# A change to a kernel

A Trainium2 kernel in raw Bass. Each change is traced through the code before it is run; then its result is given, and at the end why.

## The inputs

From the reference program:

~~~python
D_MODEL = 2048
BATCH = 1
SEQ = 512
DEPTH = 2
GRID_W = 64
CTX_LEN = 256
D_MIX = D_MODEL
D_CONV = D_MIX // 4
D_ATTN = D_MIX // 2
D_POOL = D_MIX // 4
N_HEADS = 8
V_DIM = D_ATTN // N_HEADS
QK_DIM = V_DIM // 2
ATTN_SCALE = QK_DIM ** -0.5
Q_BLOCK = 128
CONV_W = 3
POOL_WINDOWS = (2, 4, 8, 16)
N_POOL_GROUPS = 4
POOL_GROUP = D_POOL // N_POOL_GROUPS
ROPE_THETA = 10000.0
LN_EPS = 1e-5
RMS_EPS = 1e-5
DEEPNORM_ALPHA = (2 * DEPTH) ** 0.25
DEEPNORM_BETA = (8 * DEPTH) ** -0.25
SPLIT_SIZES = (D_CONV, D_CONV, D_CONV, D_CONV, D_ATTN, D_ATTN, D_ATTN, D_ATTN, D_POOL, D_POOL)
SPLIT_POINTS = tuple(int(s) for s in np.cumsum(SPLIT_SIZES)[:-1])
D_IN = sum(SPLIT_SIZES)
ATT_K_OFF = 4 * D_CONV + D_ATTN
ATT_V_END = 4 * D_CONV + 3 * D_ATTN
DEPTH_2 = 1
D_MIX_2 = D_MODEL
HEAD_DIM = 64
D_ATTN_2 = D_MIX_2 // 2
D_CONV_2 = D_MIX_2 - D_ATTN_2
N_Q_HEADS = D_ATTN_2 // HEAD_DIM
N_KV_HEADS = 4
GQA_GROUP = N_Q_HEADS // N_KV_HEADS
D_KV = N_KV_HEADS * HEAD_DIM
def setup_inputs(seed=0):
    out = dict(first_inputs(seed))
    for name, value in second_inputs(seed + 1).items():
        if name != "x":
            out[name + "_2"] = value
    return out
def setup_inputs(seed=0):
    import zlib
    import numpy as np
    out = dict(_drawn_inputs(seed))
    spreads = {}
    factors = {'ctx': 4.619,
     'b_mod': 6.473,
     'lam_q1': 8.0,
     'lam_k1': 8.0,
     'lam_q2': 8.0,
     'lam_k2': 8.0,
     'subln_g': 52.34,
     'pool_scale': 58.128,
     'sinks_2': 21.111,
     'rel_bias_2': 3.016}
    for name, (base, spread) in spreads.items():
        noise = np.random.default_rng([zlib.crc32(name.encode()), seed]).standard_normal(out[name].shape)
        drawn = base * np.exp(spread * noise) if base else spread * noise
        out[name] = __import__('jax').numpy.asarray(drawn.astype(out[name].dtype))
    for name, factor in factors.items():
        out[name] = (out[name] * factor).astype(out[name].dtype)
    return out
~~~

## The kernel

This version passes the check below. Parts that the changes do not touch are left out, as marked.

~~~python
import math
from contextlib import ExitStack
import numpy as np
import concourse.bass as bass
from concourse import mybir
F32 = mybir.dt.float32
F32R = mybir.dt.float32r
ALU = mybir.AluOpType
ACT = mybir.ActivationFunctionType
AX_X = mybir.AxisListType.X
P = 128
D = 2048
KT = D // P
SEQ, CTX = 512, 256
N_HEADS, QK = 8, 64
N_CONV, N_POOL = 4, 4
# ... lines 17 to 25 left out
MC = 256
# ... lines 27 to 62 left out
class At:
# ... lines 64 to 72 left out
    def odd(self):
# ... lines 74 to 76 left out
    def half(self):
# ... lines 78 to 84 left out
def build(nc, A, out):
    with ExitStack() as ctx:
# ... lines 87 to 107 left out
        ev = [sb(f"ev{n}", SEQ) for n in range(4)]
        evt = sb("evt", SEQ)
# ... lines 110 to 113 left out
        t1 = sb("t1", SEQ)
        t2 = sb("t2", SEQ)
# ... lines 116 to 120 left out
        edge = sb("edge", 4 * 16)
        lam = sb("lam", 2 * 8)
        sink = sb("sink", 16)
        small = sb("small", 32)
        assert MOD_TILES == 4
        acc = [psum(f"acc{n}", 512) for n in range(2)]
# ... lines 127 to 150 left out
        tile_done = sem("tile_done", 2)
        acc_free = sem("acc_free", 2)
# ... lines 153 to 167 left out
        dve_phase = sem("dve_phase")
# ... lines 169 to 171 left out
        pool_w_land = sem("pool_w_land")
        qk_ready = sem("qk_ready", 1)
        gate_used = sem("gate_used", 1)
# ... lines 175 to 185 left out
        y_done = sem("y_done", 1)
        vt_done = sem("vt_done", 1)
# ... lines 188 to 216 left out
        pool_done = sem("pool_done", 1)
# ... lines 218 to 220 left out
        def shown(s, n):
            n = (n if isinstance(n, At) else At(n)) + credits[id(s)]
            assert n.c > 0 or n.k, "a wait for nothing"
            return n.val
# ... lines 225 to 237 left out
        PASS = {"c": 0, "a": 1, "b": 2}
        TOK = {"c": CTX, "a": SEQ, "b": SEQ}
        N0 = {"c": 0, "a": 2 * N_HEADS, "b": 2 * N_HEADS + 4 * N_HEADS}
        H_AT = {"c.h": 0, "c.y": 16, "a.h": 32, "a.y": 48, "kv1": 64, "b.h": 80, "b.y": 96, "g.h": 112,
# ... lines 242 to 244 left out
        LN_AT = {"c": 0, "a": 16, "b": 32, "cln": 48, "g": 56}
        LN_NO = {"c": 0, "a": 1, "b": 2, "cln": 3, "g": 4}
        VT0 = {"c": 0, "a": 8, "kv1": 16, "b": 24, "kv2": 32}
        CONV0 = {"c": 0, "a": 4, "b": 8, "glu": 12}
        R_AT = {"c": 0, "a": 16, "b": 32, "g": 48}
        def after(phase):
            return DVE_PHASES.index(phase) + 1
        def j_at(phase, i, p=0):
            t = {n: t for n, _, t in STREAM}[phase]
            return At(TILE0[phase] + p, t, i)
        def a_at(phase, i, p=0):
            if phase == "pw":
                return At(TILE0["pw"] + p, 4, i)
            return j_at(phase, i, p) + (4 if phase == "out2" else 0)
        def chunk_at(phase, i, p=0):
# ... lines 260 to 262 left out
        def _(sp):
# ... lines 264 to 291 left out
            at = 0
# ... lines 293 to 297 left out
        def _(pool):
            def mods(phase, i, part=slice(None)):
# ... lines 300 to 302 left out
                for t in range(n * MOD_TILES)[part]:
# ... lines 304 to 306 left out
                    pool.dma_start(mraw[:, m.odd * 4 * MC:(m.odd + 1) * 4 * MC],
                                   A["wm"][bass.ds(i * (n * MOD_TILES) + (first * MOD_TILES + t), 1)])\
                        .then_inc(mraw_landed[m.odd], 16)
            def head_step(c):
                def step(i, attn=True):
                    if c + "head" in CHUNK0:
                        mods(c + "head", i)
                    if c == "c":
                        pool.wait_ge(qk_ready, shown(qk_ready, At(1, 1, i)))
# ... lines 316 to 326 left out
                    if attn:
                        pool.wait_ge(pv_done, shown(pv_done, At(8 * PASS[c], 1, i)))
# ... lines 329 to 332 left out
            def pool_weights(l, phase):
                pool.wait_ge(dve_phase, shown(dve_phase, after(phase)))
                pool.dma_start(work[:, POOLW:POOLW + 512], A["pool_w"][l]).then_inc(pool_w_land, 16)
# ... lines 336 to 346 left out
            def store(c, dst, count):
                pool.wait_ge(x_ready, shown(x_ready, count))
                pool.dma_start(dst, xy3[:, :, 0:TOK.get(c, SEQ)]).then_inc(x_st, 16)
# ... lines 350 to 359 left out
            pool.dma_start(bias_d[0:16 * P * 384].rearrange("(h q n) -> h q n", q=P, n=384),
                           evt[0:16, 0:384].unsqueeze(1).broadcast_to([16, P, 384])).then_inc(bias_st, 16)
            head_step("c")
            pool_weights(0, "chead")
            pool.wait_ge(dve_phase, shown(dve_phase, after("cpool")))
# ... lines 365 to 368 left out
            pool.wait_ge(k_st, shown(k_st, 16 * N_HEADS))
            pool.wait_ge(v_st, shown(v_st, 16 * N_HEADS))
            loop(pool, 0, 4, lambda i: mods("aconv", i))
            pool.wait_ge(dve_phase, shown(dve_phase, after("aconv")))
            head_step("a")
            pool_weights(0, "ahead")
            pool.wait_ge(dve_phase, shown(dve_phase, after("apool")))
            pool.dma_start(work[:, 0:KT * CTX].rearrange("p (k t) -> p k t", t=CTX), c1_d).then_inc(x_land, 16)
            residual("a", "aout", A["xT"])
            def kv1_store(i):
                pool.wait_ge(acc_free, shown(acc_free, a_at("kv1", i, 1) + 1))
                pool.sem_inc(pool_step, 1)
                pool.dma_start(k_ctx[1][bass.ds(i, 1)], kb[:, 0:CTX]).then_inc(k_st, 16)
                pool.wait_ge(vt_evac, shown(vt_evac, At(VT0["kv1"] + 1, 1, i)))
# ... lines 383 to 387 left out
            pool.wait_ge(k_st, shown(k_st, 2 * 16 * N_HEADS))
            pool.wait_ge(v_st, shown(v_st, 2 * 16 * N_HEADS))
            pool.wait_ge(x_st, shown(x_st, 32))
            pool.wait_ge(dve_phase, shown(dve_phase, after("bconv")))
            head_step("b")
            pool_weights(1, "bhead")
            pool.wait_ge(dve_phase, shown(dve_phase, after("bpool")))
# ... lines 395 to 397 left out
            pool.wait_ge(dve_phase, shown(dve_phase, after("kv2")))
# ... lines 399 to 406 left out
            pool.wait_ge(dve_phase, shown(dve_phase, after("pw")))
# ... lines 408 to 411 left out
        def _(act):
            def f(out, in_, func=ACT.Copy, **kw):
                return nc.scalar.activation(out, in_, func, **kw)
            def hi(j):
                act.wait_ge(raw_landed[j.odd], shown(raw_landed[j.odd], j.half.times(16) + 16))
                act.wait_ge(tile_done, shown(tile_done, j - 1))
                f(w_hi[:, j.odd * D:(j.odd + 1) * D], raw[:, j.odd * D:(j.odd + 1) * D]).then_inc(hi_done, 1)
# ... lines 419 to 425 left out
            def half_and_tanh(x, half, th):
                f(half, x, ACT.Copy, scale=0.5)
                return f(th, x, ACT.Tanh, scale=0.5)
            def conv(c):
                T, phase = TOK[c], c + "conv"
                def body(g):
                    for p in range(4):
                        j, a = j_at(phase, g, p), a_at(phase, g, p)
                        hi(j + 1)
                        x = acc[a.odd][:, 0:T]
                        if p == 0:
                            act.wait_ge(conv_done, shown(conv_done, At(CONV0[c], 1, g)))
                        act.wait_ge(tile_done, shown(tile_done, j + 1))
                        if p < 3:
                            f(ev[p][:, 0:T], x).then_inc(acc_free, 1)
                        else:
                            half_and_tanh(x, ev[3][:, 0:T], evt[:, 0:T]).then_inc(acc_free, 1)
                loop(act, 0, N_CONV, body)
            def heads(c):
                T, phase, h0 = TOK[c], c + "head", 8 * PASS[c]
                QT = T // P
                NK = T + (CTX if c != "c" else 0)
                def root(i):
                    act.wait_ge(var_ready, shown(var_ready, At(h0 - 1, 1, i)))
                    f(t2[:, 0:T], t2[:, 0:T], ACT.Sqrt).then_inc(sd_done, 1)
                def step(i, proj=True, attn=True, norm=True):
# ... lines 452 to 459 stand in the diff
                            for m in range(2):
                                e = f(maps[m][:, 0:NK], S[:, 1024 * m:1024 * m + NK], ACT.Exp,
                                      bias=small[:, m:m + 1], accum_out=small[:, 2 + m:3 + m])
                            e.then_inc(exp_done, 1)
                        if norm and p == 0:
                            root(i)
                        if proj:
                            x = acc[a.odd][:, 0:T]
                            if p == 0:
                                act.wait_ge(qk_ready, shown(qk_ready, At(h0, 1, i)))
                            if p == 2:
                                act.wait_ge(vt_done, shown(vt_done, At(VT0[c], 1, i)))
                            if p == 3:
                                act.wait_ge(gate_used, shown(gate_used, At(h0, 1, i)))
                            act.wait_ge(tile_done, shown(tile_done, j + 1))
                            if p == 0:
                                f(ev[0][:, 0:T], x, scale=QK ** -0.5).then_inc(acc_free, 1)
                            elif p < 3:
# ... lines 478 to 483 stand in the diff
                                act.wait_ge(pv_done, shown(pv_done, At(h0 - 1, 1, i)))
                            f(a_t[:, 0:NK // P * T].rearrange("p (k t) -> p k t", t=T)[:, :, P * p:P * (p + 1)],
                              S[:, 0:NK].rearrange("p (k q) -> p k q", q=P)).then_inc(at_evac, 1)
                    if attn:
                        act.wait_ge(pv_done, shown(pv_done, At(h0, 1, i)))
                        f(osq[:, 0:T], pv[:, 0:T], ACT.Square).then_inc(osq_done, 1)
                    if proj:
                        act.wait_ge(vt_done, shown(vt_done, At(VT0[c] + 1, 1, i)))
                        if c == "c" and attn:
                            act.wait_ge(v_st, shown(v_st, At(0, 16, i)))
                        f(vtok[:, 0:T], misc[:, 0:T]).then_inc(vt_evac, 1)
                act.wait_ge(dve_phase, shown(dve_phase, after(c + "conv")))
# ... lines 496 to 519 stand in the diff
                    for p in range(4):
                        j, a = j_at(phase, i, p), a_at(phase, i, p)
                        if not (last and p == 3):
                            hi(j + 1)
                        act.wait_ge(r_done, shown(r_done, At(R_AT[c] + p - 3, 4, i)))
                        act.wait_ge(tile_done, shown(tile_done, j + 1))
                        f(ev[p][:, 0:T], acc[a.odd][:, 0:T], scale=mod(which, 2, i * 4 + p)).then_inc(acc_free, 1)
                if phase == "out2":
                    loop(act, 0, 3, body)
                    body(3, last=True)
                else:
                    loop(act, 0, 4, body)
            def squares(c, T, base, count, to):
                at = LN_AT[c]
                def body(i):
                    for s in range(2):
                        act.wait_ge(d_ready, shown(d_ready, At(at + s + 1, 2, i)))
                        act.wait_ge(sq_used, shown(sq_used, At(at + s - 1, 2, i)))
                        f(to[s][:, 0:T], tile(xy, i * 2 + (base + s), T), ACT.Square).then_inc(sq_ready, 1)
                loop(act, 0, count // 2, body)
            def deviation(c, T):
                act.wait_ge(ln_var, shown(ln_var, LN_NO[c] + 1))
                f(t1[:, 0:T], t1[:, 0:T], ACT.Sqrt).then_inc(ln_sd, 1)
# ... lines 543 to 548 left out
            grant(act, m0_row, acc_free, exp_done, at_evac, vt_evac, t2_evac)
            act.wait_ge(consts, shown(consts, 7 * 16))
            f(t1[:, 0:48], vec("c0", 0, 48), ACT.Tanh, scale=0.5).then_inc(setup_act, 1)
            act.wait_ge(setup_dve, shown(setup_dve, 2))
            f(small[:, 4:8], small[:, 0:4], ACT.Exp).then_inc(setup_act, 1)
# ... lines 554 to 559 left out
            hi(At(0))
            act.wait_ge(dve_phase, shown(dve_phase, after("setup")))
            act.wait_ge(bias_st, shown(bias_st, 16))
            modulate("c.h", 1, lambda i: work[:, bass.ds(i * CTX, CTX)], CTX)
            for c, layer, l in (("c", 0, 0), ("a", 0, 0), ("b", 2, 1)):
                T = TOK[c]
                which = {"c": 1, "a": 0, "b": 2}[c]
                if c == "a":
                    act.wait_ge(x_land, shown(x_land, 16))
                    act.wait_ge(tile_done, shown(tile_done, TILE0["aconv"]))
                    modulate("a.h", 0, lambda i: tile(xy, i, SEQ), SEQ)
                if c == "b":
                    act.wait_ge(tile_done, shown(tile_done, TILE0["bconv"]))
# ... lines 573 to 577 left out
                act.wait_ge(dve_phase, shown(dve_phase, after(c + "pool")))
                act.wait_ge(tile_done, shown(tile_done, TILE0[c + "out"]))
                split_y(T)
                project_out(c, c + "out", which)
                if c == "a":
                    act.wait_ge(x_land, shown(x_land, 32))
                    act.wait_ge(tile_done, shown(tile_done, TILE0["kv1"]))
                    modulate("kv1", 3, lambda i: work[:, bass.ds(i * CTX, CTX)], CTX)
                    def kv1(i):
                        for p in range(2):
                            j, a = j_at("kv1", i, p), a_at("kv1", i, p)
                            hi(j + 1)
                            if p == 0:
                                act.wait_ge(vt_done, shown(vt_done, At(VT0["kv1"], 1, i)))
                                act.wait_ge(r_done, shown(r_done, 32))
                            else:
                                act.wait_ge(k_st, shown(k_st, At(16 * N_HEADS, 16, i)))
                            act.wait_ge(tile_done, shown(tile_done, j + 1))
                            f((ev[2], kb)[p][:, 0:CTX], acc[a.odd][:, 0:CTX]).then_inc(acc_free, 1)
                        act.wait_ge(vt_done, shown(vt_done, At(VT0["kv1"] + 1, 1, i)))
                        act.wait_ge(v_st, shown(v_st, At(16 * N_HEADS, 16, i)))
# ... lines 599 to 603 left out
            act.wait_ge(tile_done, shown(tile_done, TILE0["glu"]))
            act.drain()
            modulate("g.h", 4, lambda i: tile(xy, i, SEQ), SEQ)
            def glu(i):
                for p in range(6):
# ... lines 609 to 615 left out
                    act.wait_ge(tile_done, shown(tile_done, j + 1))
                    x = acc[a.odd][:, :]
                    if q == 0:
                        f(ev[0][:], x, scale=0.5).then_inc(acc_free, 1)
                    elif q == 1:
                        f(evt[:], x, ACT.Tanh, scale=0.5).then_inc(acc_free, 1)
                    else:
                        half_and_tanh(x, ev[2][:], ev[3][:]).then_inc(acc_free, 1)
            loop(act, 0, 4, glu)
            for p in range(4):
# ... lines 626 to 629 left out
                act.wait_ge(tile_done, shown(tile_done, j + 1))
                f((k2[:, 0:512], k2[:, 512:1024], ev[3][:], ev[1][:])[p], acc[a.odd][:, :]).then_inc(acc_free, 1)
            for v in range(2):
                act.wait_ge(vt_done, shown(vt_done, VT0["kv2"] + v + 1))
# ... lines 634 to 645 left out
            def attn2(i, proj=True, attn=True):
                for p in range(2):
# ... lines 648 to 664 left out
                    if proj:
                        if p == 1:
                            act.wait_ge(gate_used, shown(gate_used, At(24, 1, i)))
                        act.wait_ge(tile_done, shown(tile_done, j + 1))
                        if p == 0:
                            f(qb[:], acc[a.odd][:, :], scale=QK ** -0.5).then_inc(acc_free, 1)
                            if not attn:
                                deviation("cln", SEQ)
                        else:
                            half_and_tanh(acc[a.odd][:, :], ev[3][:], evt[:]).then_inc(acc_free, 1)
# ... lines 675 to 679 left out
            act.wait_ge(tile_done, shown(tile_done, TILE0["pw"]))
            split_y(SEQ, 8, 8)
            def pw(i):
                for t in range(2):
                    j = j_at("pw", i, t)
                    hi(j + 1)
                    for s in range(2):
                        m = 2 * t + s
                        a = a_at("pw", i, m)
                        act.wait_ge(dve_phase, shown(dve_phase, after("attn2")))
# ... lines 690 to 692 left out
                        else:
                            act.wait_ge(tile_done, shown(tile_done, j + 1))
                        f(ev[s][:], acc[a.odd][:, :], ACT.Identity,
                          bias=vec("b_pw", i * 4 + m)).then_inc(acc_free, 1)
            loop(act, 0, 2, pw)
            act.wait_ge(dve_phase, shown(dve_phase, after("pw")))
            act.wait_ge(tile_done, shown(tile_done, TILE0["out2"]))
# ... lines 700 to 705 left out
        def _(pe):
# ... lines 707 to 718 left out
            def weight_tile(j, a, T, h, first=False):
                pe.wait_ge(lo_done, shown(lo_done, j + 1))
                pe.wait_ge(acc_free, shown(acc_free, a - 1))
                product(acc[a.odd][:, 0:T], j, range(KT), split_before=h if first else None).then_inc(tile_done, 1)
            def reduce_mod(phase, i, c):
# ... lines 724 to 728 left out
                for v in range(nv):
                    for s in range(2):
                        at = (par * 2 + v) * MC + s * P
                        last = mm(mod_ps[:, 2 * v + s:2 * v + s + 1], macc[:, at:at + P], ones[:, 0:1],
                                  start=True, stop=True)
                last.then_inc(mod_red, 1)
            def conv(c):
                phase = c + "conv"
                def body(g):
                    for p in range(4):
                        weight_tile(j_at(phase, g, p), a_at(phase, g, p), TOK[c], H_AT[c + ".h"], p == 0)
# ... lines 740 to 742 left out
            def heads(c):
                T, phase, h0 = TOK[c], c + "head", 8 * PASS[c]
# ... lines 745 to 749 left out
                def scores(i, qt):
                    n = At(N0[c] - QT + qt, QT, i)
                    if qt == 0:
                        pe.wait_ge(qk_ready, shown(qk_ready, At(h0, 1, i)))
                        if ctx_keys:
                            pe.wait_ge(k_ld, shown(k_ld, At(16 * (h0 - 8), 16, i)))
# ... lines 756 to 765 left out
                    pe.wait_ge(a_ready, shown(a_ready, At(N0[c] - QT + qt + 1, QT, i)))
                    for k in range(NK // P):
                        last = nc.tensor.transpose(S[:, P * k:P * (k + 1)], maps[0][:, P * k:P * (k + 1)], ident[:])
                    last.then_inc(t_done, 1)
                def step(i, proj=True, attn=True, norm=True):
                    for p in range(4):
                        if proj:
                            weight_tile(j_at(phase, i, p), a_at(phase, i, p), T, H_AT[c + ".h"])
                            if mods_per and p == 3:
                                if norm:
# ... lines 776 to 781 stand in the diff
                                scores(i, p + 1)
                    if attn:
                        pe.wait_ge(at_evac, shown(at_evac, At(N0[c], QT, i)))
                        pe.wait_ge(vt_evac, shown(vt_evac, At(VT0[c], 1, i)))
                        pe.wait_ge(y_done, shown(y_done, At(h0 - 1, 1, i)))
                        if ctx_keys:
                            pe.wait_ge(v_ld, shown(v_ld, At(16 * (h0 - 8), 16, i)))
                        for k in range(NK // P):
                            last = mm(pv[:, 0:T], vtok[:, P * k:P * (k + 1)], a_t[:, k * T:(k + 1) * T],
                                      start=k == 0, stop=k == NK // P - 1)
                        last.then_inc(pv_done, 1)
                    if proj:
                        pe.wait_ge(acc_free, shown(acc_free, a_at(phase, i, 2) + 1))
                        if norm:
                            pe.wait_ge(var_ready, shown(var_ready, At(h0 - 1, 1, i)))
                        pe.wait_ge(vt_evac, shown(vt_evac, At(VT0[c], 1, i)))
# ... lines 798 to 801 left out
                        last.then_inc(vt_done, 1)
                        scores(i + 1, 0)
                    if attn:
                        pe.wait_ge(osq_done, shown(osq_done, At(h0, 1, i)))
                        if proj:
                            pe.wait_ge(vt_evac, shown(vt_evac, At(VT0[c] + 1, 1, i)))
                        else:
                            pe.wait_ge(var_ready, shown(var_ready, At(h0 - 1, 1, i)))
                        mm(misc[:, 0:T], ones[:], osq[:, 0:T], start=True, stop=True).then_inc(ms_done, 1)
                step(0, attn=False, norm=False)
                step(1, norm=False)
                loop(pe, 2, N_HEADS, step)
# ... lines 814 to 829 stand in the diff
                def body(i):
                    for p in range(4):
                        weight_tile(j_at(phase, i, p), a_at(phase, i, p), T, H_AT[c + ".y"], p == 0)
                        if phase in CHUNK0 and p >= 2:
                            reduce_mod(phase, i, p - 2)
                loop(pe, 0, 4, body)
            def mean(c, T):
                pe.wait_ge(rsum_ready, shown(rsum_ready, LN_NO[c] + 1))
                mm(pv[:, 0:T], ones[:], t1[:, 0:T], start=True, stop=True).then_inc(mean_done, 1)
# ... lines 839 to 843 left out
            grant(pe, m0_used, m0_cols, tile_done, s_ready, t_done, pv_done, vt_done, sq_used, pv2_done)
# ... lines 845 to 856 left out
            def mod0_columns(i, s):
                pe.wait_ge(m0_row, shown(m0_row, At(s + 1, 4, i)))
                for h in range(2):
                    at = 4 * s + 2 * h
                    last = mm(pv[:, bass.ds(i * 16 + at, 2)], ev[s % 2][0:2, P * h:P * (h + 1)], ident[0:2, 0:2],
# ... lines 862 to 876 left out
            for c in "cab":
# ... lines 878 to 881 left out
                if c == "a":
                    def kv1(i):
                        for p in range(2):
                            weight_tile(j_at("kv1", i, p), a_at("kv1", i, p), CTX, H_AT["kv1"], p == 0)
                        pe.wait_ge(acc_free, shown(acc_free, a_at("kv1", i, 0) + 1))
                        pe.wait_ge(vt_evac, shown(vt_evac, At(VT0["kv1"], 1, i)))
                        for t in range(CTX // P):
                            last = nc.tensor.transpose(misc[:, P * t:P * (t + 1)], ev[2][:, P * t:P * (t + 1)], ident[:])
                        last.then_inc(vt_done, 1)
# ... lines 891 to 902 left out
            for v in range(2):
                pe.wait_ge(acc_free, shown(acc_free, a_at("kv2", 0, 2 + v) + 1))
                pe.wait_ge(vt_evac, shown(vt_evac, VT0["kv2"] + v))
                for b in range(4):
                    last = nc.tensor.transpose(misc[:, P * b:P * (b + 1)], ev[3 - 2 * v][:, P * b:P * (b + 1)], ident[:])
                last.then_inc(vt_done, 1)
            pe.wait_ge(vt_evac, shown(vt_evac, VT0["kv2"] + 2))
            square_sums("cln", SEQ, 8, (ev[0], ev[2]))
            def attn2(pair, proj=True, attn=True):
                def step(i):
                    if attn:
                        pe.wait_ge(acc_free, shown(acc_free, a_at("attn2", i, -2) + 1))
# ... lines 915 to 950 left out
            def pw(i):
                for t in range(2):
                    j = j_at("pw", i, t)
                    pe.wait_ge(lo_done, shown(lo_done, j + 1))
                    for s in range(2):
                        a = a_at("pw", i, 2 * t + s)
                        pe.wait_ge(acc_free, shown(acc_free, a - 1))
                        product(acc[a.odd][:, :], j, range(8), 8 * s, H_AT["pw"]).then_inc((pw_done, tile_done)[s], 1)
# ... lines 959 to 963 left out
        def _(dve):
            tt, ts, stt = nc.vector.tensor_tensor, nc.vector.tensor_scalar, nc.vector.scalar_tensor_tensor
            phases_done = [0]
            def phase_done(name):
                dve.drain()
                dve.sem_inc(dve_phase, 1)
                assert DVE_PHASES[phases_done[0]] == name, name
                phases_done[0] += 1
            def lo(j):
                dve.wait_ge(hi_done, shown(hi_done, j + 1))
                s = slice(j.odd * D, (j.odd + 1) * D)
                tt(w_lo[:, s], raw[:, s], w_hi[:, s].bitcast(F32), ALU.subtract).then_inc(lo_done, 1)
            def modulate(c, which, src, T, both=(t1, t2)):
                h = H_AT[c]
                def body(i):
# ... lines 979 to 983 left out
                    for s in range(2):
                        dve.wait_ge(hhi_done, shown(hhi_done, At(h + s + 1, 2, i)))
                        tt(tile(h_lo, i * 2 + s, T), both[s][:, 0:T], tile(h_hi, i * 2 + s, T).bitcast(F32),
                           ALU.subtract).then_inc(hlo_done, 1)
                loop(dve, 0, KT // 2, body)
            def split_y(c, T, count=KT, base=0):
                def body(i):
                    dve.wait_ge(hhi_done, shown(hhi_done, At(H_AT[c] + 1, 1, i)))
                    tt(tile(h_lo, i, T), tile(xy, i + base, T), tile(h_hi, i, T).bitcast(F32),
                       ALU.subtract).then_inc(hlo_done, 1)
                loop(dve, 0, count, body)
            def mod_tiles(phase, i, c, tiles):
# ... lines 996 to 998 left out
                for t in tiles:
                    m = q.times(MOD_TILES) + t
                    for kk in range(4):
# ... lines 1002 to 1004 left out
                        if kk == 0:
                            dve.wait_ge(mraw_landed[m.odd], shown(mraw_landed[m.odd], m.half.times(16) + 16))
# ... lines 1007 to 1030 left out
            def conv(c, l):
                T, phase = TOK[c], c + "conv"
                v = work[:, 0:T + 2]
                y, g = t1[:, 0:T], t2[:, 0:T]
# ... lines 1035 to 1037 left out
                def body(i):
                    for p in range(4):
                        j, a = j_at(phase, i, p), a_at(phase, i, p)
                        lo(j + 1)
# ... lines 1042 to 1045 left out
                        if p == 2:
                            dve.wait_ge(acc_free, shown(acc_free, a_at(phase, i, 1) + 1))
                            tt(work[:, 1:T + 1], ev[0][:, 0:T], ev[1][:, 0:T], ALU.mult)
                            dve.drain()
                            ts(y, v[:, 0:T], vec(f"conv_w{l}", i), None, ALU.mult)
                            for tap in (1, 2):
                                dve.drain()
                                stt(y, v[:, tap:tap + T], vec(f"conv_w{l}", i + 4 * tap), y, ALU.mult, ALU.add)
                    dve.drain()
                    dve.wait_ge(acc_free, shown(acc_free, a_at(phase, i, 3) + 1))
                    tt(y, y, ev[2][:, 0:T], ALU.mult)
                    stt(g, evt[:, 0:T], 1.0, ev[3][:, 0:T], ALU.add, ALU.mult)
                    dve.drain()
                    tt(tile(xy, i, T), y, g, ALU.mult).then_inc(conv_done, 1)
# ... lines 1060 to 1063 left out
            def heads(c, l):
                T, phase, h0 = TOK[c], c + "head", 8 * PASS[c]
# ... lines 1066 to 1069 left out
                def head_norm(i):
                    dve.wait_ge(sd_done, shown(sd_done, At(h0 - 1, 1, i)))
                    nc.vector.reciprocal(t2[:, 0:T], t2[:, 0:T])
                    dve.drain()
                    tt(t2[:, 0:T], pv[:, 0:T], t2[:, 0:T], ALU.mult)
                    dve.drain()
                    y = tile(xy, i + 2, T)
                    stt(y, t2[:, 0:T], vec(f"subln{l}"), y, ALU.mult, ALU.mult).then_inc(y_done, 1)
                def mean_square(i):
                    dve.wait_ge(ms_done, shown(ms_done, At(h0 - 1, 1, i)))
                    ts(t2[:, 0:T], misc[:, 0:T], 1.0 / P, EPS, ALU.mult, ALU.add).then_inc(var_ready, 1)
                def step(i, proj=True, attn=True, norm=True):
                    for p in range(4):
                        n = At(N0[c] - QT + p, QT, i)
                        if attn and p < QT:
                            dve.wait_ge(s_ready, shown(s_ready, n + 1))
                            nc.vector.tensor_reduce(small[:, 0:2], S3[:, :, 0:NK], AX_X, ALU.max,
# ... lines 1087 to 1094 stand in the diff
                            dve.drain()
                            ts(small[:, 6:7], small[:, 5:6], lam[:, l:l + 1], None, ALU.mult)
                            dve.drain()
                            ts(maps[1][:, 0:NK], maps[1][:, 0:NK], small[:, 6:7], None, ALU.mult)
                            dve.drain()
                            stt(maps[0][:, 0:NK], maps[0][:, 0:NK], small[:, 4:5], maps[1][:, 0:NK],
                                ALU.mult, ALU.add).then_inc(a_ready, 1)
                        if norm and p == 0:
                            head_norm(i)
                        if proj and mods_per and p in (1, 2):
                            mod_tiles(phase, i, 0, (2 * p - 2, 2 * p - 1))
                        if proj and p == 3:
                            dve.drain()
                            dve.wait_ge(acc_free, shown(acc_free, a_at(phase, i, 1) + 1))
                            if attn:
                                dve.wait_ge(s_ready, shown(s_ready, At(N0[c], QT, i)))
                            if c == "c":
# ... lines 1112 to 1114 left out
                                nc.vector.tensor_copy(kb[:, 0:T], ev[1][:, 0:T]).then_inc(qk_ready, 1)
                            else:
                                for x, o in ((ev[0], qb), (ev[1], kb)):
                                    if x is ev[1]:
                                        dve.drain()
                                    tt(t2[:], x[:], rope[:, 0:SEQ], ALU.mult)
                                    nc.vector.stream_shuffle(t1[:], x[:], SWAP)
                                    dve.drain()
                                    tt(t1[:], t1[:], rope[:, SEQ:2 * SEQ], ALU.mult)
                                    dve.drain()
                                    last = tt(o[:, 0:SEQ], t1[:], t2[:], ALU.add)
                                last.then_inc(qk_ready, 1)
                    if proj and mods_per:
                        mod_columns(phase, i, 0)
                    if proj:
                        dve.wait_ge(acc_free, shown(acc_free, a_at(phase, i, 3) + 1))
                        stt(tile(xy, i + 4, T), evt[:, 0:T], 1.0, ev[3][:, 0:T], ALU.add, ALU.mult).then_inc(gate_used, 1)
                step(0, attn=False, norm=False)
                step(1, norm=False)
                loop(dve, 2, N_HEADS, step)
                step(N_HEADS, proj=False)
                mean_square(N_HEADS + 1)
                head_norm(N_HEADS + 1)
                if phase == "ahead":
                    one_plus((2, 3))
                if phase == "bhead":
                    one_plus((4,))
                phase_done(phase)
            def pooling(c, l):
                T, phase = TOK[c], c + "pool"
                L = T + 2 * PAD
                box = [work[:, 528 * n:528 * n + L] for n in range(3)]
                d = work[:, 1584:1584 + T]
# ... lines 1148 to 1158 stand in the diff
                        m = L - 2 * n + 1
                        tt(box[dst][:, 0:m], box[src][:, 0:m], box[src][:, n:n + m], ALU.add)
                        src, n, dst = dst, 2 * n, (2 if dst == 1 else 1)
                    dve.drain()
                    o = PAD - w // 2
# ... lines 1164 to 1177 stand in the diff
                        ALU.mult, ALU.mult).then_inc(pool_done, 1)
                phase_done(phase)
            def project_out(c, phase, alpha):
                T = TOK.get(c, SEQ)
                nc.vector.memset(t1[:, 0:T], 0.0)
                dve.drain()
                def body(i, last=False):
                    for p in range(4):
                        if not (last and p == 3):
                            lo(j_at(phase, i, p) + 1)
# ... lines 1188 to 1191 left out
                        dve.wait_ge(acc_free, shown(acc_free, a_at(phase, i, p) + 1))
                        dve.wait_ge(xin_land[p % 2], shown(xin_land[p % 2], At(R_AT[c] // 2 + p // 2, 2, i).times(16) + 16))
                        r = tile(xy, i * 4 + p, T)
                        stt(r, (qb, kb)[p % 2][:, 0:T], alpha, ev[p][:, 0:T], ALU.mult, ALU.add)
                        dve.drain()
                        tt(t1[:, 0:T], t1[:, 0:T], r, ALU.add).then_inc(r_done, 1)
# ... lines 1198 to 1206 left out
            def centred(c, T, base, count):
# ... lines 1208 to 1210 left out
                ts(t2[:, 0:T], pv[:, 0:T], 1.0 / (count * P), None, ALU.mult)
                dve.drain()
                def centre(k):
                    x = tile(xy, k + base, T)
                    tt(x, x, t2[:, 0:T], ALU.subtract).then_inc(d_ready, 1)
                loop(dve, 0, count, centre)
            def variance(c, T, count):
                dve.wait_ge(sq_used, shown(sq_used, LN_AT[c] + count))
                ts(t1[:, 0:T], misc[:, 0:T], 1.0 / (count * P), EPS, ALU.mult, ALU.add).then_inc(ln_var, 1)
            def normalise(c, T, base, count):
                dve.wait_ge(ln_sd, shown(ln_sd, LN_NO[c] + 1))
                nc.vector.reciprocal(t1[:, 0:T], t1[:, 0:T])
                dve.drain()
                def scale(k):
                    x = tile(xy, k + base, T)
                    tt(x, x, t1[:, 0:T], ALU.mult).then_inc(n_ready, 1)
                loop(dve, 0, count, scale)
            nc.vector.memset(ones[:], 1.0)
            grant(dve, lo_done, mod_used, mod_out, conv_done, qk_ready, gate_used, var_ready, y_done, r_done, b_used,
                  u2_ready, ypw_done, pool_done, y2_done, gs_done)
# ... lines 1231 to 1241 left out
            nc.vector.tensor_reduce(small[:, 0:4], t1p, AX_X, ALU.add).then_inc(setup_dve, 1)
# ... lines 1243 to 1254 left out
            tt(evt[0:16, 0:384], evt[0:16, 0:384], misc[0:16, 0:384], ALU.add).then_inc(setup_dve, 1)
# ... lines 1256 to 1425 left out
def edge_table():
    T = 64
    out = np.zeros((4, 16), np.float32)
    for g, w in enumerate(WINDOWS):
        for e in range(16):
            t = e if e < 8 else T - 16 + e
            lo, hi = max(t - w // 2, 0), min(t + w - w // 2, T)
# ... lines 1433 to 1511 left out
~~~

## The check

Each version is built for the chip and then run in the instruction-level simulator with its race detector on. The run must end, and the outputs must be finite and agree with the reference within bounds. A version can fail by a data race, a semaphore race, a deadlock, NaN or inf, wrong values, a read of memory that it has not written, or a refusal by the build. The simulator fills memory that was never written with NaN and refuses most reads of bytes that still belong to an earlier tile. The race detector takes semaphore waits and drains, with what follows from them, as order. Queue order serves between TensorE's matmuls and transposes, except in the row-tile case below; on another engine it does not order a compute instruction's write after an earlier compute instruction's read, whatever the distance. It also counts as data races, when nothing orders them, two engines on one PSUM bank and 32-partition quadrant, reads included; two matmuls from different row tiles of one tiling mode into one bank and quadrant; and two Pool instructions in which different Q7 cores both read or both write the same 16 partitions, the cores being counted from each operand's start partition. A wait on an engine's compute instruction covers its earlier compute instructions. Most reads of SBUF or PSUM bytes last written under another tensor's name are refused, padding included.

## Change 1, to the kernel above

~~~diff
--- before.py
+++ after.py
@@ -452,8 +452,7 @@
                     for p in range(4):
                         j, a = j_at(phase, i, p), a_at(phase, i, p)
                         n = At(N0[c] - QT + p, QT, i)
-                        if proj:
-                            hi(j + 1)
+                        hi(j + 1 if proj else j_at(c + "pool", 0, p + 1))
                         if attn and p < QT:
                             act.wait_ge(nb_ready, shown(nb_ready, n + 1))
                             act.wait_ge(t_done, shown(t_done, n))
@@ -478,6 +477,8 @@
                                 f(ev[p][:, 0:T], x).then_inc(acc_free, 1)
                             else:
                                 half_and_tanh(x, ev[3][:, 0:T], evt[:, 0:T]).then_inc(acc_free, 1)
+                        else:
+                            pool_tile(c, p)
                         if attn and p < QT:
                             act.wait_ge(t_done, shown(t_done, n + 1))
                             if p == 0:
@@ -496,24 +497,27 @@
                 step(0, attn=False, norm=False)
                 step(1, norm=False)
                 loop(act, 2, N_HEADS, step)
+                act.wait_ge(qk_ready, shown(qk_ready, h0 + N_HEADS))
+                act.wait_ge(vt_done, shown(vt_done, VT0[c] + N_HEADS))
+                act.wait_ge(gate_used, shown(gate_used, h0 + N_HEADS))
                 step(N_HEADS, proj=False)
                 root(N_HEADS + 1)
+            def pool_tile(c, t):
+                phase, T, g = c + "pool", TOK[c], t // 2
+                j, a = j_at(phase, 0, t), a_at(phase, 0, t)
+                if g >= 2:
+                    act.wait_ge(pool_done, shown(pool_done, 4 * PASS[c] + g - 1))
+                act.wait_ge(tile_done, shown(tile_done, j + 1))
+                u, half, th = ((ev[0], ev[3], evt), (ev[1], ev[2], t1))[g % 2]
+                x = acc[a.odd][:, 0:T]
+                if t % 2 == 0:
+                    f(u[:, 0:T], x).then_inc(acc_free, 1)
+                else:
+                    half_and_tanh(x, half[:, 0:T], th[:, 0:T]).then_inc(acc_free, 1)
             def pooling(c):
-                T, phase = TOK[c], c + "pool"
-                act.wait_ge(dve_phase, shown(dve_phase, after(c + "head")))
-                def group(g):
-                    for p in range(2):
-                        j, a = j_at(phase, g, p), a_at(phase, g, p)
-                        hi(j + 1)
-                        x = acc[a.odd][:, 0:T]
-                        act.wait_ge(pool_done, shown(pool_done, 4 * PASS[c] + g))
-                        act.wait_ge(tile_done, shown(tile_done, j + 1))
-                        if p == 0:
-                            f(ev[0][:, 0:T], x).then_inc(acc_free, 1)
-                        else:
-                            half_and_tanh(x, ev[3][:, 0:T], evt[:, 0:T]).then_inc(acc_free, 1)
-                for g in range(N_POOL):
-                    group(g)
+                for t in range(4, 8):
+                    hi(j_at(c + "pool", 0, t) + 1)
+                    pool_tile(c, t)
             def project_out(c, phase, which):
                 T = TOK.get(c, SEQ)
                 def body(i, last=False):
@@ -776,6 +780,8 @@
                                     pe.wait_ge(var_ready, shown(var_ready, At(h0 - 1, 1, i)))
                                 pe.wait_ge(vt_evac, shown(vt_evac, At(VT0[c], 1, i)))
                                 reduce_mod(phase, i, 0)
+                        else:
+                            weight_tile(j_at(c + "pool", 0, p), a_at(c + "pool", 0, p), T, H_AT[c + ".h"])
                         if attn and p < QT:
                             transposes(i, p)
                             if p + 1 < QT:
@@ -814,16 +820,19 @@
                 step(N_HEADS, proj=False)
             def pooling(c):
                 T, phase = TOK[c], c + "pool"
-                pe.wait_ge(pool_w_land, shown(pool_w_land, 16 * (PASS[c] + 1)))
                 def mix(g):
                     pe.wait_ge(box_ready, shown(box_ready, 4 * PASS[c] + g + 1))
                     pe.wait_ge(pool_done, shown(pool_done, 4 * PASS[c] + g))
                     mm(pv[:, 0:T], work[:, POOLW + P * g:POOLW + P * (g + 1)], work[:, 1584:1584 + T],
                        start=True, stop=True).then_inc(box_mm, 1)
-                pe.wait_ge(y_done, shown(y_done, 8 * (PASS[c] + 1)))
-                for g in range(N_POOL):
-                    for p in range(2):
-                        weight_tile(j_at(phase, g, p), a_at(phase, g, p), T, H_AT[c + ".h"])
+                for t in range(4, 8):
+                    weight_tile(j_at(phase, 0, t), a_at(phase, 0, t), T, H_AT[c + ".h"])
+                    if t == 4:
+                        pe.wait_ge(pool_w_land, shown(pool_w_land, 16 * (PASS[c] + 1)))
+                        pe.wait_ge(y_done, shown(y_done, 8 * (PASS[c] + 1)))
+                    if t % 2 == 0:
+                        mix(t // 2 - 2)
+                for g in (2, 3):
                     mix(g)
             def project_out(c, phase):
                 T = TOK.get(c, SEQ)
@@ -1087,8 +1096,7 @@
                                                     negate=True).then_inc(nb_ready, 1)
                         if norm and p == 0:
                             mean_square(i)
-                        if proj:
-                            lo(j_at(phase, i, p) + 1)
+                        lo(j_at(phase, i, p) + 1 if proj else j_at(c + "pool", 0, p + 1))
                         if attn and p < QT:
                             dve.wait_ge(exp_done, shown(exp_done, n + 1))
                             nc.vector.reciprocal(small[:, 4:6], small[:, 2:4])
@@ -1148,11 +1156,13 @@
                 nc.vector.memset(box[0][:, 0:PAD], 0.0)
                 nc.vector.memset(box[0][:, PAD + T:L], 0.0)
                 for g, w in enumerate(WINDOWS):
-                    for p in range(2):
-                        lo(j_at(phase, g, p) + 1)
+                    for t in ((5,), (6, 7), (8,), ())[g]:
+                        lo(j_at(phase, 0, t))
+                    u_in, half, th = ((ev[0], ev[3], evt), (ev[1], ev[2], t1))[g % 2]
+                    cut = small[:, 8:24]
                     dve.wait_ge(acc_free, shown(acc_free, a_at(phase, g, 0) + 1))
                     u = box[0][:, PAD:PAD + T]
-                    nc.vector.tensor_copy(u, ev[0][:, 0:T])
+                    nc.vector.tensor_copy(u, u_in[:, 0:T])
                     src, n, dst = 0, 1, 1
                     while n < w:
                         dve.drain()
@@ -1164,14 +1174,14 @@
                     s = box[src]
                     stt(d, s[:, o:o + T], 1.0 / w, u, ALU.mult, ALU.subtract)
                     for at, e in ((0, 0), (T - 8, 8)):
-                        tt(t1[:, e:e + 8], s[:, o + at:o + at + 8], edge[:, 16 * g + e:16 * g + e + 8], ALU.mult)
+                        tt(cut[:, e:e + 8], s[:, o + at:o + at + 8], edge[:, 16 * g + e:16 * g + e + 8], ALU.mult)
                     dve.drain()
                     for at, e in ((0, 0), (T - 8, 8)):
-                        last = tt(d[:, at:at + 8], t1[:, e:e + 8], u[:, at:at + 8], ALU.subtract)
+                        last = tt(d[:, at:at + 8], cut[:, e:e + 8], u[:, at:at + 8], ALU.subtract)
                     dve.drain()
                     dve.sem_inc(box_ready, 1)
                     dve.wait_ge(acc_free, shown(acc_free, a_at(phase, g, 1) + 1))
-                    stt(t2[:, 0:T], evt[:, 0:T], 1.0, ev[3][:, 0:T], ALU.add, ALU.mult)
+                    stt(t2[:, 0:T], th[:, 0:T], 1.0, half[:, 0:T], ALU.add, ALU.mult)
                     dve.drain()
                     dve.wait_ge(box_mm, shown(box_mm, 4 * PASS[c] + g + 1))
                     stt(tile(xy, 12 + g, T), pv[:, 0:T], vec(f"pool_s{l}", g), t2[:, 0:T],
~~~

### Trace

1. Hunks in order.
 - ACT `step`, first line: `hi` now also runs when `proj` is false, on pool tiles 1 to 4 (`raw`, `w_hi`, `hi_done`).
 - ACT `step`, `else: pool_tile(c, p)`: evacuates `acc` into ev, evt, t1 (`acc_free`).
 - ACT before `step(N_HEADS, proj=False)`: waits on `qk_ready`, `vt_done`, `gate_used`; new `pool_tile`; `pooling` cut to tiles 4 to 7, its `dve_phase` wait gone.
 - PE `step`: pool tiles 0 to 3 multiplied in the last step.
 - PE `pooling`: tiles 4 to 7 interleaved with `mix`; `pool_w_land` and `y_done` waits moved after tile 4.
 - DVE `step`: `lo` also for pool tiles 1 to 4.
 - DVE `pooling`: `lo` for tiles 5 to 8 spread over the groups; alternate inputs (ev[0], ev[3], evt) and (ev[1], ev[2], t1); edge scratch moved from t1 to `small[:, 8:24]`.

2. Tile counts, with B the first pool tile. ACT: step 7, p=3 runs `hi(j + 1)` = B. The last step gives `hi` B+1 to B+4; `pooling` gives `hi_done` for B+5 to B+8. DVE: step 7 gives lo B, the last step B+1 to B+4, and `((5,), (6, 7), (8,), ())` gives B+5 to B+8. PE runs B to B+3, then B+4 to B+7. Tile B+8 is the first out tile, as before. No tile is skipped or repeated. `j_at(phase, 0, t)` equals `At(B + t, 2, 0)`, the same number as `j_at(phase, t // 2, t % 2)`, so parity of `raw` and `acc` is unchanged.

3. Names. `pool_tile` is defined after `heads` but inside the same ACT function, and `heads` is called only later in that function, so the name is bound. The `else` lines hang on `if proj:` in both ACT and PE.

4. Can the last step hang? At p=0 ACT's `hi` B+1 needs `tile_done` at B, which step 7's fourth tile gives. DVE's lo B+1 follows. PE's tile B needs lo B (step 7) and `acc_free` at `a - 1`, the evacuation of step 7's tile 2. ACT then does exp, root, and `pool_tile(c, 0)`, whose `tile_done` is given by PE before `transposes(i, p)`. At p=1 PE needs lo B+1 and the freeing of step 7's tile 3; at p=2 it needs pool tile 0 freed, which ACT did at p=0. With QT=2 for "c", p=2 and 3 are bare tile work. The order on each engine matches a projecting step, so no cycle closes here.

5. Are the three added ACT waits satisfiable? `qk_ready` h0+8 comes in DVE step 7, p=3; `gate_used` h0+8 at the end of DVE step 7, after `acc_free` of tile 3, which ACT has already given. `vt_done` VT0+8 equals `At(VT0[c] + 1, 1, i)` at i=7, already waited for in step 7. What DVE's path to that gate needs of ACT, such as step-7 exps and evacuations, is all earlier on ACT.

6. Does `pool_tile` 0 to 3 overwrite live data? Tile 0 writes ev[0]: its last reader is DVE's step-7 rope multiply (or the qb/kb production for "c"), before `qk_ready`. Tile 1 writes ev[3] and evt: last read by the gate `stt` carrying `gate_used`. Tile 2 writes ev[1]: `qk_ready`. Tile 3 writes ev[2], last read by the V transposes carrying `vt_done`, and t1, last used by the rope before `qk_ready` (for "c", by conv, earlier still). A `mod_columns` use, if any, precedes `gate_used` on DVE and is covered by that wait. The last step's printed DVE work (`mean_square`, `head_norm`, softmax) uses t2, small, maps and xy, not t1. The bodies of `one_plus` and the map aliases are left out. Each overwrite that the printed lines show is ordered.

7. Pooling phase by hand, first group. ACT t=4: `hi` B+5 needs tiles 0 to 3 done; then `pool_tile` waits `pool_done` 4·PASS+1. PE: tile 4 needs lo B+4 and pool tile 2 freed, both from the last step; then weights and `y_done`, both independent of later ACT work; then `mix(0)`. DVE g=0: lo B+5 uses that `hi`, tiles 0 and 1 are already freed, `box_ready` goes up, `mix(0)` runs, `pool_done` becomes 1. ACT then frees tile 4. No cycle.

8. Middle: ACT t=5 does `hi` B+6 (tile 4 done), and tile 5 evacuates once PE has run it after `mix(0)`, with tile 3 freed. ACT t=6 does `hi` B+7 (needs tile 5) before waiting `pool_done` 2. DVE g=1 needs lo B+6 and B+7: the second hi stands before ACT's `pool_done` 2 wait, so the suspected ring is open. PE tile 6 needs tile 4 freed, then `mix(1)` gets `box_ready` 2. `pool_done` 2 follows.

9. Last: ACT evacuates 6; t=7 does `hi` B+8 after tile 6; DVE g=2 lo B+8 follows. PE tile 7 needs tile 5 freed and lo B+7; ACT tile 7 waits `pool_done` 2, already met. DVE g=2 reads tiles 4 and 5, `mix(2)` has `pool_done` 2; g=3 reads tiles 6 and 7, `mix(3)` has `pool_done` 3. Everything ends.

10. Alternate input sets in reuse: tiles 4 and 5 overwrite ev[0], ev[3], evt after `pool_done` 1, which DVE raises after its g=0 reads. Tiles 6 and 7 overwrite ev[1], ev[2], t1 after `pool_done` 2, after the g=1 reads. DVE's `acc_free` waits `a_at(phase, g, 0) + 1` and `a_at(phase, g, 1) + 1` match tiles 2g and 2g+1 before the reads. `project_out` memsets t1 after `phase_done` drained DVE, and ACT writes ev again only after `after(c + "pool")`.

11. Would old edge scratch in t1 have met tile 3? It now goes to `cut = small[:, 8:24]`: 16 columns inside the 32 of `small`. Head steps print uses of columns 0 to 6 only. The two writes are read after `dve.drain()`; the next group's writes come after further drains. Left-out lines may use columns 8 to 23 elsewhere; nothing printed shows a value kept there.

12. PSUM. Pool matmuls in the last step write `acc`, never pv or misc. `mix` writes pv only after `y_done` 8·(PASS+1), behind the last `head_norm` read; that wait also covers ACT's Square read through `osq_done` and the chain to `var_ready`. The Trainium skill's PSUM page says engines must be kept apart by bank and quadrant; `acc` handover keeps `tile_done` and `acc_free`.

13. The removed ACT wait on `after(c + "head")`: it guarded ev, evt overwrite, now guarded by step 6's waits and `pool_done`. `w_hi` is guarded by `tile_done`, and `w_lo` through `hi_done`. The moved `pool_w_land` wait still stands before the first `mix`. On PE, h_hi and h_lo stay intact until `split_y`, which waits `TILE0[c + "out"]`, all eight pool tiles.

14. The riskiest new access is ACT's tanh into t1 at pool tile 3 while DVE is still in its last head step. It closes on `act.wait_ge(qk_ready, shown(qk_ready, h0 + N_HEADS))`, with `gate_used` covering the later DVE work, and t1 freed of the edge scratch. The residual risk is a left-out use of t1 or `small[:, 8:24]`. The forecast is a pass.

Verdict before the run: it passes the check (chance of passing: 87 in 100).

### Result

The version passed the check.

## Why change 1 passed

A near version deadlocked:

~~~text
DeadlockException: Deadlock detected!
simulate(): machine quiescent with 7 timeline(s) still parked — deadlock:
  Core 0: DVE waits for ACT, ACT waits for DVE.
  The program has branches, so an instruction said to be still to come may never run.
  Core 0: DVE is stuck at I-11941 (TensorTensor, kernel.py:983): hi_done (Sem109) is 54 and must be >= 55. ACT I-2115 (Activation, kernel.py:414) would add 1, but comes 3 instructions after I-2111, where ACT is stuck; 87 more instructions would add to it.
[cut]
~~~

From that version to this one:

~~~diff
--- before.py
+++ after.py
@@ -826,11 +826,12 @@
                     mm(pv[:, 0:T], work[:, POOLW + P * g:POOLW + P * (g + 1)], work[:, 1584:1584 + T],
                        start=True, stop=True).then_inc(box_mm, 1)
-                for g in range(N_POOL):
-                    if g < 2:
-                        for p in range(2):
-                            weight_tile(j_at(phase, g + 2, p), a_at(phase, g + 2, p), T, H_AT[c + ".h"])
-                    if g == 0:
+                for t in range(4, 8):
+                    weight_tile(j_at(phase, 0, t), a_at(phase, 0, t), T, H_AT[c + ".h"])
+                    if t == 4:
                         pe.wait_ge(pool_w_land, shown(pool_w_land, 16 * (PASS[c] + 1)))
                         pe.wait_ge(y_done, shown(y_done, 8 * (PASS[c] + 1)))
+                    if t % 2 == 0:
+                        mix(t // 2 - 2)
+                for g in (2, 3):
                     mix(g)
             def project_out(c, phase):
@@ -1156,7 +1157,6 @@
                 nc.vector.memset(box[0][:, PAD + T:L], 0.0)
                 for g, w in enumerate(WINDOWS):
-                    if g < 2:
-                        for p in range(2):
-                            lo(j_at(phase, g + 2, p) + 1)
+                    for t in ((5,), (6, 7), (8,), ())[g]:
+                        lo(j_at(phase, 0, t))
                     u_in, half, th = ((ev[0], ev[3], evt), (ev[1], ev[2], t1))[g % 2]
                     cut = small[:, 8:24]
~~~

The riskiest place is the weight-split handshake in pooling. ACT runs `hi` for tile B+5+k, then `pool_tile`, whose `pool_done` wait (tiles 4 and 5: one group; 6 and 7: two) needs DVE to finish a group. DVE must therefore not ask, inside a group, for a `hi` that ACT issues only after that group's `pool_done`.

The near version did. In group 0 its `lo(j_at(phase, g + 2, p) + 1)` asked for B+5 and B+6. ACT does `hi` B+6 only at t=5, after `pool_tile(c, 4)`, which waits for the first `pool_done`, raised at the end of DVE's group 0. For pass "c", B is 16 conv tiles plus 32 head tiles, 48, if conv starts the stream. `lo` 54 needs `hi_done` 55, and the message has 54 against 55. ACT's parked instruction is likely that `pool_done` wait; the message does not name it.

`for t in ((5,), (6, 7), (8,), ())[g]:` cuts the cycle. Group 0 asks only for B+5, issued before tile 4's wait. Group 1 asks for B+6 and B+7, the latter issued before tile 6's wait for two. Group 2 asks for B+8, issued before tile 7's wait, which is already met. The deciding rule is from the code: each in-order engine's waits must be met by increments not behind its own.

On a chip. No chip run of this version is shown, and a pass in the simulator leaves that open.

The trace in hindsight. The forecast was right. Steps 7 to 9 decided it. Step 7 gives group 0 only `lo` B+5, and step 8 checks that "the second hi stands before ACT's `pool_done` 2 wait"; recounted, `hi` B+7 runs at t=6 before `pool_tile` 6, as stated. One detail of step 6 is off: the last printed reader of ev[0] in step 7 is the `stream_shuffle` after the rope multiply, which also comes before `qk_ready`, so its conclusion stands. Steps 6 and 11 rested partly on left-out lines: uses of t1 in `one_plus` and of `small[:, 8:24]` elsewhere. The clean run leaves no race or wrong value from either in the simulator.

To carry over. When weight-split work is moved ahead across two engines, check for each group that every `hi` the consumer asks for is issued before the producer's wait on that same group's completion.
